# A change to a kernel

A Trainium2 kernel in raw Bass. Each change is traced through the code before it is run; then its result is given, and at the end why.

## The inputs

From the reference program:

~~~python
D_MODEL = 1024
BATCH = 1
SEQ = 128
DEPTH = 1
DEC_BATCH = 1
DEC_SEQ = 512
PAST_LEN = 128
GRID_W = 64
HEAD_DIM = 64
N_Q_HEADS = 8
N_KV_HEADS = 2
GQA_GROUP = N_Q_HEADS // N_KV_HEADS
D_ATTN = N_Q_HEADS * HEAD_DIM
D_KV = N_KV_HEADS * HEAD_DIM
RWKV_HEAD = 64
N_RWKV_HEADS = 8
D_RWKV = N_RWKV_HEADS * RWKV_HEAD
DECAY_LORA = 32
AAA_LORA = 32
GATE_LORA = 96
D_RWKV_IN = 3 * D_RWKV + 2 * DECAY_LORA + 2 * AAA_LORA + GATE_LORA
D_IN = D_ATTN + 2 * D_KV + D_RWKV_IN
D_MIX = D_ATTN + D_RWKV
RWKV_SPLITS = [D_RWKV, 2 * D_RWKV, 3 * D_RWKV, 3 * D_RWKV + 2 * DECAY_LORA, 3 * D_RWKV + 2 * DECAY_LORA + 2 * AAA_LORA]
N_GROUPS = 4
EXPERTS_PER_GROUP = 4
N_EXPERTS = N_GROUPS * EXPERTS_PER_GROUP
TOP_K_FINE = 2
D_EXPERT = 512
Q_BLOCK = 128
ROPE_THETA = 10000.0
NORM_EPS = 1e-6
GN_EPS = 64e-5
DECAY_SCALE = 0.6065306597
kernel_name = 'hymba_gqa_rwkv7_hmoe_diffusion_step'
~~~

The reference program's inputs, by name, type and shape:

~~~text
x_prompt: float32 [1, 128, 1024]
x_sample: float32 [1, 512, 1024]
cache_k: float32 [1, 1, 128, 2, 64]
cache_v: float32 [1, 1, 128, 2, 64]
state_rwkv: float32 [1, 1, 2, 8, 64, 64]
c: float32 [1, 1024]
c_ctx: float32 [1024]
w_mod: float32 [1, 1024, 6144]
b_mod: float32 [1, 6144]
norm1_g: float32 [1, 1024]
norm2_g: float32 [1, 1024]
w_in: float32 [1, 1024, 2528]
mu_shift: float32 [1, 2, 1760]
q_norm_g: float32 [1, 64]
k_norm_g: float32 [1, 64]
w0: float32 [1, 2, 512]
w_lora_up: float32 [1, 2, 32, 512]
a0: float32 [1, 2, 512]
a_lora_up: float32 [1, 2, 32, 512]
g_lora_up: float32 [1, 96, 512]
k_k: float32 [1, 512]
k_a: float32 [1, 512]
r_k: float32 [1, 8, 64]
ln_x_g: float32 [1, 512]
ln_x_b: float32 [1, 512]
w_out: float32 [1, 1024, 1024]
router_c: float32 [1, 1024, 4]
router_c_b: float32 [1, 4]
router_f: float32 [1, 1024, 16]
router_f_b: float32 [1, 16]
exp_gate: float32 [1, 16, 1024, 512]
exp_up: float32 [1, 16, 1024, 512]
exp_down: float32 [1, 16, 512, 1024]
~~~

## The kernel

This version passes the check below. Parts that the changes do not touch are left out, as marked.

~~~python
from contextlib import ExitStack
import numpy as np
import concourse.bass as bass
from concourse import mybir
F32 = mybir.dt.float32
I32 = mybir.dt.int32
ACT = mybir.ActivationFunctionType
ALU = mybir.AluOpType
AX = mybir.AxisListType
P = 128
D = 1024
KT = D // P
T_CTX, T_LAT = 128, 512
T = T_CTX + T_LAT
NTT = T // P
# ... lines 16 to 29 left out
NG, EPG, NE = 4, 4, 16
# ... lines 31 to 33 left out
FIXED = (1, 0)
# ... lines 35 to 106 left out
class Chain:
    def __init__(self, eng, sem):
        self.eng, self.sem, self.n = eng, sem, 0
    def __call__(self, ins):
        self.n += 1
        ins.then_inc(self.sem, 1)
        self.eng.wait_ge(self.sem, self.n)
def build(nc, x_prompt, x_sample, cache_k, cache_v, state_rwkv, c, c_ctx, w_mod, b_mod, norm1_g, norm2_g, w_in,
          mu_shift, q_norm_g, k_norm_g, w0, w_lora_up, a0, a_lora_up, g_lora_up, k_k, k_a, r_k, ln_x_g, ln_x_b,
          w_out, router_c, router_c_b, router_f, router_f_b, exp_gate, exp_up, exp_down, consts,
          y_prompt, y_sample, new_cache_k, new_cache_v, new_state):
    ctx = ExitStack()
    with ctx:
# ... lines 120 to 126 left out
        ps = ctx.enter_context(nc.psum_tensor("ps", [P, 8, 512], F32))
# ... lines 128 to 162 left out
        router = take(KT, NG + NE)
        rbias = take(NG + NE)
        ssq, rstd = take(NTT), take(NTT)
# ... lines 166 to 256 left out
        small = [
# ... lines 258 to 264 left out
            (router[:, :, 0:NG], router_c[0].rearrange("(k p) n -> p k n", p=P)),
            (router[:, :, NG:], router_f[0].rearrange("(k p) n -> p k n", p=P)),
            (rbias[:, 0:NG], router_c_b[0].partition_broadcast(P)),
            (rbias[:, NG:], router_f_b[0].partition_broadcast(P)),
# ... lines 269 to 274 left out
        with nc.Block() as block:
# ... lines 276 to 330 left out
            def _(act):
# ... lines 332 to 346 left out
                def deviation(tt):
# ... lines 348 to 350 left out
                    act.activation(rstd[:, tt:tt + 1], ssq[:, tt:tt + 1], ACT.Sqrt).then_inc(std_ok, 1)
# ... lines 352 to 420 left out
            def _(dve):
# ... lines 422 to 439 left out
                def scaled(tt):
# ... lines 441 to 445 left out
                    ch(dve.reciprocal(rstd[:, one], rstd[:, one]))
                    ch(dve.scalar_tensor_tensor(xs[:, tt, :], xs[:, tt, :], rstd[:, one], gain1[:, cc, :],
# ... lines 448 to 472 left out
                for z in range(2):
                    for m, lo, hi in ((P, 0, NET - 1), (GATE_LORA, NET - 1, NET)):
                        ins = dve.tensor_tensor(mu_c0[0:m, lo:hi], mu_c0[0:m, lo:hi], mu[0:m, z, lo:hi], ALU.subtract)
                        ch(ins) if z == 0 or lo == 0 else ins.then_inc(mu_ready, 1)
# ... lines 477 to 483 left out
                def turned_heads(tt):
# ... lines 485 to 503 left out
                    for k in range(4):
                        ins = dve.tensor_tensor(o4[:, :, k, :], x4[:, :, k ^ 1, :],
                                                s4[:, k, :].unsqueeze(1).to_broadcast([P, 10, 16]), ALU.mult)
                    ch(ins)
# ... lines 508 to 512 left out
                for n, e in enumerate(E_ORDER):
# ... lines 514 to 516 left out
                    for k, off in ((0, 0), (1, 2)):
                        for (a, b), base in (((0, T_CTX), 0), ((T_CTX, T), T_CTX + 1)):
                            ins = dve.scalar_tensor_tensor(o[:, a:b], r_[:, base + off:base + off + b - a],
                                                           mu[0:m, k, e:e + 1], o[:, a:b], ALU.mult, ALU.add)
                            if k == 1 and a:
                                ins.then_inc(shift_ok, 1)
                            else:
                                ch(ins)
# ... lines 525 to 531 left out
                    for J in ROW_AT.get(n, ()):
# ... lines 533 to 537 left out
                        ins = dve.tensor_tensor(row, ps[0:2, 6, :], brow2[0:2, J % 2, :], ALU.add)
                        if J not in (4, 5):
                            ins.then_inc(row_ok, 1)
                            continue
                        ins.then_inc(row_tmp, 1)
# ... lines 543 to 1173 left out
        with nc.Block() as block:
# ... lines 1175 to 1223 left out
            def _(pe):
# ... lines 1225 to 1235 left out
                def inner(s):
# ... lines 1237 to 1240 left out
                    for p in range(2):
                        for j in range(NC4):
                            h = p * NC4 + j
                            for z in range(2):
                                X = (T1 if z == 0 else T2)[g % 2]
# ... lines 1246 to 1523 left out
                            dve.tensor_tensor(ya, ya, rows(ps, q)[:, BY, :].rearrange("q (h n) -> q h n", n=C), ALU.add).then_inc(y_ok[z], 1)
        HALF = NC4 * T
        rwT, yn = view(CB, NC4, T), view(CB + HALF, NCH, NC4, C)
        catT = [attnX, rwT]
        WOUT = CHM
        h2 = [view(P + D, D), view(P, D), view(CB + HALF + 2 * D, D), view(CB + HALF + D, D), view(CB + HALF, D)]
        XS = 53000 - NTT * D
        xs2 = view(XS, NTT, D)
        gate2 = view(XS - 2 * D, 2, D)
        RING, PIECE = XS - 2 * D - 9 * KT * FE, KT * FE
        h2T = view(CB + HALF + 3 * D, 2, 4, P)
        def h2T_of(tt, k4):
            return h2T[:, tt % 2] if k4 else rwT[:, :, tt * P:(tt + 1) * P]
        assert YACC + NCH * NC4 * C <= XS - 2 * D and RING >= CB + HALF
        wg = [view(RING + j * PIECE, KT, FE) for j in (1, 7, 5)]
        wu = [view(RING + j * PIECE, KT, FE) for j in (2, 3, 6)]
        wd = [view(RING + j * PIECE, 4, D) for j in (8, 4, 0)]
        assert CB + HALF + 4 * D <= RING + PIECE and CB + 2 * HALF <= RING + PIECE and RING + 3 * PIECE <= CHM
        assert CHM + 2 * KT * 512 <= RING + 6 * PIECE and CHM + (NCH + 4) * CHUNK + HALF <= RING + 8 * PIECE
        ld_g, ld_u, ld_d = ([sem(f"{n}_{u}") for u in range(3)] for n in ("ld_gate_w", "ld_up_w", "ld_down_w"))
        ld_xg, y_st = [sem("ld_xg_0"), sem("ld_xg_1")], sem("y_stored")
        def gate_of(e):
            return exp_gate[0][bass.ds(e, 1)].squeeze(0).rearrange("(p k) n -> p k n", p=P)
        def up_of(e):
            return exp_up[0][bass.ds(e, 1)].squeeze(0).rearrange("(p k) n -> p k n", p=P)
        def down_of(e):
            return exp_down[0][bass.ds(e, 1)].squeeze(0).rearrange("(p k) n -> p k n", p=P)
        def expert_at(eng, n):
            return eng.value_load(plan_i[0:1, n:n + 1], min_val=0, max_val=NE - 1)
        def row_at(eng, n):
            return eng.value_load(plan_i[0:1, NE + n:NE + n + 1], min_val=0, max_val=(NE - 1) * T)
        xg = [view(P, D), view(CB + D, D)]
        SEGS = [[] for _ in range(NR)]
        FIRST_ROUND, LAST_ROUND = [], []
        for n in range(NE):
            at, to = sum(CAPQ[:n]), sum(CAPQ[:n + 1])
            FIRST_ROUND.append(at // 4)
            LAST_ROUND.append((to - 1) // 4)
            for r in range(at // 4, (to - 1) // 4 + 1):
                lo, hi = max(at, 4 * r), min(to, 4 * r + 4)
                SEGS[r].append((n, lo - 4 * r, lo - at, hi - lo))
        def load_rows(eng, r):
            for n, c0, q0, nq in SEGS[r]:
                if n < len(FIXED):
                    src = xg_d[FIXED[n] * T + QROWS * q0:FIXED[n] * T + QROWS * (q0 + nq), :]
                else:
                    src = xg_d[bass.ds(row_at(eng, n) + QROWS * q0, QROWS * nq), :]
                eng.dma_start(xg[r % 2][QROWS * c0:QROWS * (c0 + nq)], src).then_inc(ld_xg[r % 2], 16)
        def rows_landed(r):
            return 16 * sum(len(SEGS[i]) for i in range(r % 2, r + 1, 2))
        lv = [LORA_AT]
        def small_view(*shape):
            v = view(lv[0], *shape)
            lv[0] += int(np.prod(shape))
            assert lv[0] <= LORA_AT + 4 * D_RWKV
            return v
        gmean, gvar = small_view(NCH * NC4), small_view(NCH * NC4)
        logits = small_view(NTT, NG + NE)
        mxc, m2c, gsum, m1f, m2f, e2 = (small_view(NTT) for _ in range(6))
        eqc, ghot, expc, lsel, eq1, hot1, l2, hot2 = (small_view(NTT, 4) for _ in range(8))
        prod = small_view(NTT, NE)
        route_w, shift_w = view(COND_AT, 2, KT, NG + NE), view(lv[0], 2, KT, NG + NE)
        E12, prod2 = small_view(2, NTT, NE), small_view(2, NTT, NE)
        mod_cols, base, ssq_half = small_view(2, 2, KT), small_view(2, NG + NE), small_view(2)
        Msum, posn = small_view(NTT, NE), small_view(NTT, NE)
        offs = small_view(NTT + 1, NE)
        cnt, ntile, incl, one16, spare = (small_view(NE) for _ in range(5))
        key, rank, over, capE, outE, ovsum, ovpos = (small_view(NE) for _ in range(7))
        sq, sq2 = small_view(NE, NE), small_view(NE, NE)
        plan_f, over_f = small_view(2, NE), small_view(1 + 2 * NOV)
        back_f, limit_f = small_view(2, NTT), small_view(2, NTT)
        (ld_x5, ld_m2, ld_g2b, bl_ok, gm_ok, gsq_ok, gv_ok,
         gs_ok, yn_ok, yT_mm, g_mm, cat_ok, mix_mm, x2_ok, ss_ok, v2_ok, sd2_ok, h2_ok, h2T_mm, h2T_ok, lg_mm,
         ec_ok, ex_ok, d2_ok, e2_ok, m_ok, rank_mm, slot_ok, table_ok, dve5, act5) = (sem(n) for n in (
             "ld_x5", "ld_mods2", "ld_gate2", "bl_ok", "gm_ok", "gsq_ok", "gv_ok",
             "gs_ok", "yn_ok", "yT_mm", "g_mm", "cat_ok", "mix_mm", "x2_ok",
             "ss_ok", "v2_ok", "sd2_ok", "h2_ok", "h2T_mm", "h2T_ok", "lg_mm",
             "ec_ok", "ex_ok", "d2_ok", "e2_ok", "m_ok", "rank_mm", "slot_ok", "table_ok", "dve5", "act5"))
# ... lines 1602 to 1608 stand in the diff
            @block.sync
            def _(sp):
                load_wout(sp, 1)
                for tt in range(NTT):
                    src_x = x_prompt[0] if tt == 0 else x_sample[0, (tt - 1) * P:tt * P, :]
                    sp.dma_start(xs2[:, tt, :], src_x).then_inc(ld_x5, 16)
                for a, i in enumerate((2, 1)):
                    for cc in range(2):
                        sp.dma_start(mod_cols[:, a, cc, :], mod_d[cc, D * i:D * (i + 1)].rearrange("(k p) -> p k", p=P),
                                     allow_slow_non_contiguous=True).then_inc(ld_cols, 16)
                for i, dst, done in ((2, gain2, ld_m2), (1, shift2, ld_m2), (3, gate2, ld_g2b)):
                    for cc in range(2):
                        sp.dma_start(dst[:, cc, :], mod_d[cc, D * i:D * (i + 1)].partition_broadcast(P)).then_inc(done, 16)
                sp.dma_start(wu[0], exp_up[0, FIXED[0]].rearrange("(p k) n -> p k n", p=P)).then_inc(ld_u[0], 16)
                sp.wait_ge(cat_ok, NTT)
                sp.dma_start(wg[0], exp_gate[0, FIXED[0]].rearrange("(p k) n -> p k n", p=P)).then_inc(ld_g[0], 16)
                sp.dma_start(wd[0], exp_down[0, FIXED[0]].rearrange("(p k) n -> p k n", p=P)).then_inc(ld_d[0], 16)
                sp.wait_ge(mix_mm, 2 * NTT - 1)
# ... lines 1627 to 1633 stand in the diff
                for b, (t0, t1) in enumerate(BATCHES):
                    pool.wait_ge(slot_ok, b + 1)
                    for tt in range(t0, t1):
                        for r in range(2):
                            pool.indirect_dma_start(
                                out=xg_d, out_offset=bass.IndirectOffsetOnAxis(ap=slot_i[:, r * NTT + tt:r * NTT + tt + 1], axis=0),
                                in_=h2[tt], in_offset=None).then_inc(scattered[b], 16)
            @block.scalar
            def _(act):
                def square(tt):
                    act.wait_ge(gm_ok, tt + 1)
                    act.activation(yn[:, 2 * tt:2 * tt + 2], yacc[:, 2 * tt:2 * tt + 2], ACT.Square).then_inc(gsq_ok, 1)
                def root(tt):
                    act.wait_ge(gv_ok, tt + 1)
                    gv = gvar[:, 8 * tt:8 * tt + 8]
                    act.activation(gv, gv, ACT.Sqrt).then_inc(gs_ok, 1)
                square(0)
                square(1)
                root(0)
                act.wait_ge(ld_bo, 64)
                for c4 in range(NC4):
                    ins = act.activation(bonus2[:, c4, :], bonus2[:, c4, :], ACT.Identity, bias=lnbv[:, c4:c4 + 1])
                ins.then_inc(bl_ok, 1)
                for tt in range(2, NTT):
                    square(tt)
                    root(tt - 1)
                root(NTT - 1)
                def x2_turned(tt):
                    act.wait_ge(h2T_mm, 2 * tt + 1)
                    act.activation(h2T_of(tt, 0), ps[:, 6, :].rearrange("p (k t) -> p k t", t=P), ACT.Copy).then_inc(h2T_ok, 1)
                    if tt < NTT - 1:
                        act.wait_ge(h2T_mm, 2 * tt + 2)
                        act.activation(h2T_of(tt, 1), ps[:, 7, :].rearrange("p (k t) -> p k t", t=P), ACT.Copy).then_inc(h2T_ok, 1)
                def root_square(tt):
                    act.wait_ge(v2_ok, tt + 1)
                    act.activation(rstd[:, tt:tt + 1], ssq[:, tt:tt + 1], ACT.Sqrt).then_inc(sd2_ok, 1)
                def sum_squares(tt):
                    act.wait_ge(x2_ok, tt + 1)
                    act.activation(h2[tt], xs2[:, tt, :], ACT.Square, accum_out=ssq[:, tt:tt + 1]).then_inc(ss_ok, 1)
                    root_square(tt)
                def half_squares(tt, half):
                    if half:
                        act.wait_ge(x2_ok, tt + 1)
                    else:
                        act.wait_ge(x2a_ok, 1)
                    cols = slice(512 * half, 512 * half + 512)
                    act.activation(h2[tt][:, cols], xs2[:, tt, cols], ACT.Square, accum_out=ssq_half[:, half:half + 1]).then_inc(ss_ok, 1)
                sum_squares(0)
                sum_squares(1)
                x2_turned(0)
                sum_squares(2)
                x2_turned(1)
                x2_turned(2)
                sum_squares(3)
                x2_turned(3)
                half_squares(4, 0)
                x2_turned(4)
                half_squares(4, 1)
                root_square(4)
                act.wait_ge(ec_ok, len(BATCHES))
                act.activation(expc, expc, ACT.Exp).then_inc(ex_ok, 1)
                act.wait_ge(d2_ok, len(BATCHES))
                act.activation(e2, e2, ACT.Exp).then_inc(e2_ok, 1)
                for b, (t0, t1) in enumerate(BATCHES):
                    act.wait_ge(scattered[b], 32 * (t1 - t0))
                load_rows(act, 0)
                act.wait_ge(table_ok, 1)
                load_rows(act, 1)
            @block.tensor
            def _(pe):
                def turn(tt):
                    pe.wait_ge(yn_ok, tt + 1)
                    if tt >= 2:
                        pe.wait_ge(cat_ok, tt - 1)
                    heads = yn[:, 2 * tt:2 * tt + 2].rearrange("p a b c -> p (a b c)")
                    for c4 in range(NC4):
                        mm = pe.transpose(ps[:, tt % 2, c4 * P:(c4 + 1) * P], heads[:, c4 * P:(c4 + 1) * P], ident)
                    mm.then_inc(yT_mm, 1)
                    for c4 in range(NC4):
                        mm = pe.matmul(ps[:, 6 + tt % 2, c4 * P:(c4 + 1) * P], glora[0:GATE_LORA, c4 * P:(c4 + 1) * P],
                                       gate_in[0:GATE_LORA, tt * P:(tt + 1) * P], start=True, stop=True)
                    mm.then_inc(g_mm, 1)
                def mix_half(tt, half, k4):
                    b = 2 + 2 * (tt % 2) + half
                    for j in range(NC4):
                        mm = pe.matmul(ps[:, b, :], catT[k4][:, j, tt * P:(tt + 1) * P], wout[:, half, NC4 * k4 + j, :],
                                       start=(k4 == 0 and j == 0), stop=(k4 == 1 and j == NC4 - 1))
                    if k4:
                        mm.then_inc(mix_mm, 1)
                def mix_attn(tt):
                    if tt >= 2:
                        pe.wait_ge(x2_ok, tt - 1)
                    for half in range(2):
                        mix_half(tt, half, 0)
                def mix_rwkv(tt):
                    pe.wait_ge(cat_ok, tt + 1)
                    for half in range(2):
                        mix_half(tt, half, 1)
                def x2_turn(tt, halves=(0, 1)):
                    if tt == 0:
                        pe.wait_ge(cat_ok, NTT)
                    elif 0 in halves:
                        pe.wait_ge(h2T_ok, 2 * tt)
                    for half in halves:
                        if tt < NTT - 1 or half:
                            pe.wait_ge(x2_ok, tt + 1)
                        else:
                            pe.wait_ge(x2a_ok, 1)
                        for k in range(4):
                            mm = pe.transpose(ps[:, 6 + half, k * P:(k + 1) * P], xs2[:, tt, (4 * half + k) * P:(4 * half + k + 1) * P], ident)
                        mm.then_inc(h2T_mm, 1)
                def base_logits():
                    pe.wait_ge(rw_ok, 1)
                    pe.wait_ge(cat_ok, NTT)
                    pe.matmul(ps[:, 1, 160:160 + 2 * KT * (NG + NE)], ones, shift_w.rearrange("p c k n -> p (c k n)"),
                              start=True, stop=True).then_inc(base_mm, 1)
                def route_logits(tt):
                    cc = 0 if tt == 0 else 1
                    pe.wait_ge(rw_ok, 2)
                    for k in range(KT):
                        if tt < NTT - 1 or k < 4:
                            pe.wait_ge(h2T_ok, 2 * tt + 1 + k // 4)
                        else:
                            pe.wait_ge(h2c_ok, 1)
                        mm = pe.matmul(ps[:, 0 if tt < 3 else 1, tt * 32:tt * 32 + NG + NE], h2T_of(tt, k // 4)[:, k % 4, :],
                                       route_w[:, cc, k, :], start=(k == 0), stop=(k == KT - 1))
                    mm.then_inc(lg_mm, 1)
                def ranks(b, t0, t1):
                    pe.wait_ge(m_ok, b + 1)
                    pe.wait_ge(x2_ok, NTT - 1)
                    n, at = (t1 - t0) * NE, rank_at(b)
                    chosen = Msum[:, t0:t1, :].rearrange("p t e -> p (t e)")
                    pe.matmul(ps[:, 4 + b % 2, at:at + n], stricttri, chosen, start=True, stop=True)
                    pe.matmul(ps[:, 4 + b % 2, at + P:at + P + n], ones, chosen, start=True, stop=True).then_inc(rank_mm, 1)
                pe.wait_ge(ld_at, 64)
                pe.wait_ge(ld_wout[0], 192)
                mix_half(0, 0, 0)
                mix_half(1, 0, 0)
                turn(0)
                turn(1)
                pe.wait_ge(ld_wout[1], 48)
                mix_half(0, 1, 0)
                mix_half(1, 1, 0)
                mix_rwkv(0)
                turn(2)
                mix_rwkv(1)
                turn(3)
                mix_attn(2)
                turn(4)
                mix_rwkv(2)
                base_logits()
                x2_turn(0)
                mix_attn(3)
                route_logits(0)
                x2_turn(1)
                mix_rwkv(3)
                route_logits(1)
                x2_turn(2)
                pe.wait_ge(x2_ok, 3)
# ... lines 1793 to 1806 stand in the diff
            @block.vector
            def _(dve):
                ch = Chain(dve, dve5)
                def bc(v, n):
                    return v.unsqueeze(2).to_broadcast([P, v.shape[1], n])
                def tile_of(v, tt):
                    return v[:, 2 * tt:2 * tt + 2].rearrange("p a b c -> p (a b) c")
                def centre(tt):
                    ya, gm = tile_of(yacc, tt), gmean[:, 8 * tt:8 * tt + 8]
                    ch(dve.tensor_reduce(gm, ya, AX.X, ALU.add))
                    ch(dve.tensor_scalar(gm, gm, 1.0 / C, None, ALU.mult))
                    dve.tensor_tensor(ya, ya, bc(gm, C), ALU.subtract).then_inc(gm_ok, 1)
                def spread(tt):
                    gv = gvar[:, 8 * tt:8 * tt + 8]
                    dve.wait_ge(gsq_ok, tt + 1)
                    ch(dve.tensor_reduce(gv, tile_of(yn, tt), AX.X, ALU.add))
                    dve.tensor_scalar(gv, gv, 1.0 / C, GN_EPS, ALU.mult, ALU.add).then_inc(gv_ok, 1)
                def scaled(tt):
                    gv = gvar[:, 8 * tt:8 * tt + 8]
                    dve.wait_ge(gs_ok, tt + 1)
                    ch(dve.reciprocal(gv, gv))
                    dve.tensor_tensor(tile_of(yn, tt), tile_of(yacc, tt), bc(gv, C), ALU.mult).then_inc(yn_ok, 1)
                def by_c4(v):
                    return v.rearrange("p (a t) -> p a t", t=P)
                def cat(tt):
                    tok = slice(tt * P, (tt + 1) * P)
                    t5 = rwT[:, :, tok]
                    dve.wait_ge(yT_mm, tt + 1)
                    ch(dve.tensor_tensor(t5, by_c4(ps[:, tt % 2, :]), bc(lngv, P), ALU.mult))
                    if tt == 0:
                        dve.wait_ge(bl_ok, 1)
                    ch(dve.tensor_tensor(t5, t5, bonus2[:, :, tok], ALU.add))
                    dve.wait_ge(g_mm, tt + 1)
                    dve.tensor_tensor(t5, t5, by_c4(ps[:, 6 + tt % 2, :]), ALU.mult).then_inc(cat_ok, 1)
                def routing_weights():
                    dve.wait_ge(ld_cols, 64)
                    for cc in range(2):
                        ins = dve.tensor_tensor(shift_w[:, cc], router, mod_cols[:, 1, cc].unsqueeze(2).to_broadcast([P, KT, NG + NE]), ALU.mult)
                    ins.then_inc(rw_ok, 1)
                    for cc in range(2):
                        ins = dve.tensor_tensor(route_w[:, cc], router, mod_cols[:, 0, cc].unsqueeze(2).to_broadcast([P, KT, NG + NE]), ALU.mult)
                    ins.then_inc(rw_ok, 1)
                def base_row():
                    dve.wait_ge(base_mm, 1)
                    both = ps[:, 1, 160:160 + 2 * KT * (NG + NE)].rearrange("p (c k n) -> p c n k", c=2, k=KT)
                    for cc in range(2):
                        ins = dve.tensor_reduce(base[:, cc], both[:, cc], AX.X, ALU.add)
                    ch(ins)
                    ch(dve.tensor_tensor(base, base, rbias.unsqueeze(1).to_broadcast([P, 2, NG + NE]), ALU.add))
                def residual(tt, halves=(0, 1)):
                    cc = 0 if tt == 0 else 1
                    dve.wait_ge(ld_x5, 16 * NTT)
                    if tt == 0:
                        dve.wait_ge(ld_g1, 64)
                    b = 2 + 2 * (tt % 2)
                    for half in halves:
                        cols = slice(512 * half, 512 * half + 512)
                        dve.wait_ge(mix_mm, 2 * tt + 1 + half)
                        ch(dve.tensor_tensor(h2[tt][:, cols], ps[:, b + half, :], gate1[:, cc, cols], ALU.mult))
                        ins = dve.tensor_tensor(xs2[:, tt, cols], xs2[:, tt, cols], h2[tt][:, cols], ALU.add)
                        if half or tt == NTT - 1:
                            ins.then_inc(x2_ok if half else x2a_ok, 1)
                def scale_of(tt):
                    if tt < NTT - 1:
                        dve.wait_ge(ss_ok, tt + 1)
                    else:
                        dve.wait_ge(ss_ok, NTT + 1)
                        ch(dve.tensor_tensor(ssq[:, tt:tt + 1], ssq_half[:, 0:1], ssq_half[:, 1:2], ALU.add))
                    dve.tensor_scalar(ssq[:, tt:tt + 1], ssq[:, tt:tt + 1], 1.0 / D, EPS, ALU.mult, ALU.add).then_inc(v2_ok, 1)
                    dve.wait_ge(sd2_ok, tt + 1)
                    ch(dve.reciprocal(rstd[:, tt:tt + 1], rstd[:, tt:tt + 1]))
                def turned_half(tt):
                    dve.wait_ge(h2T_mm, 2 * tt + 2)
                    dve.tensor_copy(h2T_of(tt, 1), ps[:, 7, :].rearrange("p (k t) -> p k t", t=P)).then_inc(h2c_ok, 1)
                def normed(tt):
                    cc = 0 if tt == 0 else 1
                    ch(dve.scalar_tensor_tensor(h2[tt], xs2[:, tt, :], rstd[:, tt:tt + 1], gain2[:, cc, :], ALU.mult, ALU.mult))
                    dve.tensor_tensor(h2[tt], h2[tt], shift2[:, cc, :], ALU.add).then_inc(h2_ok, 1)
                def first_max(hot, eq, vals, mx, m2):
                    n = vals.shape[1]
                    ch(dve.tensor_reduce(mx, vals, AX.X, ALU.max))
                    ch(dve.tensor_tensor(eq, vals, bc(mx, 4), ALU.is_equal))
                    ch(dve.tensor_tensor(eq, eq, cst("prio").unsqueeze(1).to_broadcast([P, n, 4]), ALU.mult))
                    ch(dve.tensor_reduce(m2, eq, AX.X, ALU.max))
                    ch(dve.tensor_tensor(hot, eq, bc(m2, 4), ALU.is_equal))
                def choose(b, t0, t1):
                    n, ts = t1 - t0, slice(t0, t1)
                    dve.wait_ge(lg_mm, t1)
                    for tt in range(t0, t1):
                        ins = dve.scalar_tensor_tensor(logits[:, tt], ps[:, 0 if tt < 3 else 1, tt * 32:tt * 32 + NG + NE], rstd[:, tt:tt + 1],
                                                       base[:, 0 if tt == 0 else 1], ALU.mult, ALU.add)
                    ch(ins)
                    lc = logits[:, ts, 0:NG]
                    first_max(ghot[:, ts], eqc[:, ts], lc, mxc[:, ts], m2c[:, ts])
                    dve.tensor_tensor(expc[:, ts], lc, bc(mxc[:, ts], 4), ALU.subtract).then_inc(ec_ok, 1)
                    by_group = logits[:, ts, NG:].rearrange("p t (g e) -> p t g e", g=NG)
                    picked = ghot[:, ts].unsqueeze(3).to_broadcast([P, n, NG, EPG])
                    ch(dve.tensor_tensor(prod[:, ts].rearrange("p t (g e) -> p t g e", g=NG), by_group, picked, ALU.mult))
                    ch(dve.tensor_reduce(lsel[:, ts], prod[:, ts].rearrange("p t (g e) -> p t e g", g=NG), AX.X, ALU.add))
                    first_max(hot1[:, ts], eq1[:, ts], lsel[:, ts], m1f[:, ts], m2c[:, ts])
                    ch(dve.scalar_tensor_tensor(l2[:, ts], hot1[:, ts], -BIG, lsel[:, ts], ALU.mult, ALU.add))
                    first_max(hot2[:, ts], eq1[:, ts], l2[:, ts], m2f[:, ts], m2c[:, ts])
                    dve.tensor_tensor(e2[:, ts], m2f[:, ts], m1f[:, ts], ALU.subtract).then_inc(d2_ok, 1)
                    for r, hot in ((0, hot1), (1, hot2)):
                        ins = dve.tensor_tensor(E12[:, r, ts].rearrange("p t (g e) -> p t g e", g=NG),
                                                hot[:, ts].unsqueeze(2).to_broadcast([P, n, NG, EPG]), picked, ALU.mult)
                    ch(ins)
                    dve.tensor_tensor(Msum[:, ts], E12[:, 0, ts], E12[:, 1, ts], ALU.add).then_inc(m_ok, 1)
                def place_rows(b, t0, t1):
                    n, ts = t1 - t0, slice(t0, t1)
                    dve.wait_ge(rank_mm, b + 1)
                    at, bank = rank_at(b), ps[:, 4 + b % 2]
                    for tt in range(t0, t1):
                        ch(dve.tensor_tensor(offs[:, tt + 1], offs[:, tt], bank[:, at + P + (tt - t0) * NE:at + P + (tt - t0 + 1) * NE], ALU.add))
                    ch(dve.tensor_tensor(posn[:, ts], bank[:, at:at + n * NE].rearrange("p (t e) -> p t e", e=NE), offs[:, ts], ALU.add))
                    ch(dve.tensor_tensor(prod2[:, :, ts], E12[:, :, ts], posn[:, ts].unsqueeze(1).to_broadcast([P, 2, n, NE]), ALU.mult))
                    ch(dve.tensor_reduce(slot_f[:, :, ts], prod2[:, :, ts], AX.X, ALU.add))
                    dve.tensor_copy(slot_i[:, :].rearrange("p (r t) -> p r t", r=2)[:, :, ts], slot_f[:, :, ts]).then_inc(slot_ok, 1)
                centre(0)
                centre(1)
                spread(0)
                centre(2)
                scaled(0)
                spread(1)
                centre(3)
                scaled(1)
                cat(0)
                spread(2)
                centre(4)
                scaled(2)
                cat(1)
                spread(3)
                scaled(3)
                cat(2)
                spread(4)
                scaled(4)
                routing_weights()
                residual(0)
                dve.wait_ge(ld_m2, 64)
                scale_of(0)
                normed(0)
                cat(3)
                residual(1)
                cat(4)
                scale_of(1)
                normed(1)
                ch(dve.memset(one16, 1.0))
                ch(dve.tensor_copy(offs[:, 0], cst("expert_row")))
                residual(2)
                base_row()
# ... lines 1957 to 1972 stand in the diff
                ch(dve.tensor_tensor(cnt, offs[:, NTT], cst("expert_row"), ALU.subtract))
                ch(dve.scalar_tensor_tensor(key, cnt, 16.0, cst("tie"), ALU.mult, ALU.add))
                ch(dve.tensor_tensor(sq, key.unsqueeze(1).to_broadcast([P, NE, NE]), key.unsqueeze(2).to_broadcast([P, NE, NE]), ALU.is_gt))
                ch(dve.tensor_reduce(rank, sq, AX.X, ALU.add))
                ch(dve.tensor_tensor(sq, rank.unsqueeze(1).to_broadcast([P, NE, NE]),
                                     cst("rank_of").unsqueeze(2).to_broadcast([P, NE, NE]), ALU.is_equal))
                ch(dve.tensor_tensor(sq, sq, cst("tile_iota").unsqueeze(1).to_broadcast([P, NE, NE]), ALU.mult))
                ch(dve.tensor_reduce(plan_f[:, 0], sq, AX.X, ALU.add))
                ch(dve.tensor_scalar(plan_f[:, 1], plan_f[:, 0], float(T), None, ALU.mult))
                dve.tensor_copy(plan_i[:, :], plan_f.rearrange("p a n -> p (a n)")).then_inc(table_ok, 1)
        yo, hid, xgT, sg, hidT = view(CB, D), view(CB + 2 * D, FE), view(P + D, KT, P), view(P + 2 * D, FE), view(LORA_AT + 4 * D_RWKV, 4, P)
        assert CB + 2 * D + FE <= RING and P + 2 * D + FE <= _CONST["prio"][0] and lv[0] <= LORA_AT + 4 * D_RWKV
        (xgT_mm, xgT_ok, g6_mm, u6_mm, sg_ok, hsg_ok, hid_ok, hT6_mm, hT6_ok, y6_mm, yo_a, yo_v) = (sem(n) for n in (
            "xgT_mm", "xgT_ok", "gate_mm", "up_mm", "sig6_ok", "gsig_ok", "hid_ok", "hidT_mm", "hidT_ok", "down_mm",
            "yo_act", "yo_dve"))
        over_ok, dve6 = sem("over_ok"), sem("dve6")
        (o_rows, o_gate, o_up, o_down, o_xt, o_xo, o_gm, o_um, o_sg, o_hs, o_hid, o_ht, o_ho, o_ym, o_ya, o_yv, o_st) = (sem(n) for n in (
            "o_rows", "o_gate_w", "o_up_w", "o_down_w", "o_turned", "o_turn_ok", "o_gate_mm", "o_up_mm", "o_sig", "o_gsig", "o_hid",
            "o_hid_mm", "o_hidT", "o_down_mm", "o_y_act", "o_y_dve", "o_stored"))
        GA, UP, XT0, HT, Y0 = 0, 1, 2, 4, 5
        OSLOT = NE % 3
        def tiles_of(r):
            if len(SEGS[r]) == 1:
                return [(0, P, SEGS[r][0][0])]
            w = 64 if SEGS[r][0][3] == 2 else 32
            return [(QROWS * c, w, n) for n, c0, _, nq in SEGS[r] for c in range(c0, c0 + nq, w // QROWS)]
        def n_over(eng):
            return eng.value_load(over_i[0:1, 0:1], min_val=0, max_val=NOV)
        with nc.Block() as block:
            @block.sync
            def _(sp):
# ... lines 2004 to 2009 stand in the diff
                    r = LAST_ROUND[n - 3]
                    e = expert_at(sp, n)
                    if k == 0:
                        sp.wait_ge(g6_mm, r + 1)
                        sp.dma_start(wg[n % 3], gate_of(e)).then_inc(ld_g[n % 3], 16)
                    elif k == 1:
                        sp.wait_ge(u6_mm, r + 1)
                        sp.dma_start(wu[n % 3], up_of(e)).then_inc(ld_u[n % 3], 16)
                    else:
                        sp.wait_ge(y6_mm, r + 1)
                        sp.dma_start(wd[n % 3], down_of(e)).then_inc(ld_d[n % 3], 16)
                sp.wait_ge(over_ok, 1)
                more = n_over(sp)
                with sp.If(more > 0):
                    held = LAST_ROUND[NE - 3]
                    sp.wait_ge(g6_mm, held + 1)
                    sp.wait_ge(u6_mm, held + 1)
                    sp.wait_ge(y6_mm, held + 1)
                    with sp.Fori(0, NOV) as j:
                        with sp.If(j < more):
                            e = sp.value_load(over_i[0:1, bass.ds(j + 1, 1)], min_val=0, max_val=NE - 1)
                            sp.wait_ge(o_gm, j + 1)
                            sp.dma_start(wg[OSLOT], gate_of(e)).then_inc(o_gate, 16)
                            sp.wait_ge(o_um, j + 1)
                            sp.dma_start(wu[OSLOT], up_of(e)).then_inc(o_up, 16)
                            sp.wait_ge(o_ym, j + 1)
                            sp.dma_start(wd[OSLOT], down_of(e)).then_inc(o_down, 16)
            @block.tensor
            def _(pe):
                def x_turn(r):
                    pe.wait_ge(ld_xg[r % 2], rows_landed(r))
                    for k in range(KT):
                        mm = pe.transpose(ps[:, XT0 + k // 4, (k % 4) * P:(k % 4 + 1) * P], xg[r % 2][:, k::KT], ident)
                    mm.then_inc(xgT_mm, 1)
                def gate_up(r):
                    pe.wait_ge(xgT_ok, r + 1)
                    for w, b, landed_, done in ((wg, GA, ld_g, g6_mm), (wu, UP, ld_u, u6_mm)):
                        for n, _, q0, _ in SEGS[r]:
                            if q0 == 0:
                                pe.wait_ge(landed_[n % 3], 16 * (n // 3 + 1))
                        for k in range(KT):
                            for c, m, n in tiles_of(r):
                                mm = pe.matmul(ps[c:c + m, b, :], xgT[:, k, c:c + m], w[n % 3][:, k, :], start=(k == 0), stop=(k == KT - 1))
                        mm.then_inc(done, 1)
                def h_turn(r):
                    pe.wait_ge(hid_ok, r + 1)
                    for k in range(4):
                        mm = pe.transpose(ps[:, HT, k * P:(k + 1) * P], hid[:, k::4], ident)
                    mm.then_inc(hT6_mm, 1)
                def down(r):
                    for n, _, q0, _ in SEGS[r]:
                        if q0 == 0:
                            pe.wait_ge(ld_d[n % 3], 16 * (n // 3 + 1))
                    pe.wait_ge(hT6_ok, r + 1)
                    if r:
                        pe.wait_ge(yo_a, r)
                        pe.wait_ge(yo_v, r)
                    for half in range(2):
                        for k in range(4):
                            for c, m, n in tiles_of(r):
                                mm = pe.matmul(ps[c:c + m, Y0 + half, :], hidT[:, k, c:c + m], wd[n % 3][:, k, half * 512:(half + 1) * 512],
                                               start=(k == 0), stop=(k == 3))
                    mm.then_inc(y6_mm, 1)
                x_turn(0)
                gate_up(0)
                x_turn(1)
                h_turn(0)
                for r in range(1, NR):
                    gate_up(r)
                    if r + 1 < NR:
                        x_turn(r + 1)
                    down(r - 1)
                    h_turn(r)
                down(NR - 1)
                pe.wait_ge(over_ok, 1)
                more = n_over(pe)
                with pe.If(more > 0):
# ... lines 2087 to 2090 left out
                    with pe.Fori(0, NOV) as j:
                        with pe.If(j < more):
# ... lines 2093 to 2111 left out
                            for half in range(2):
                                for k in range(4):
                                    mm = pe.matmul(ps[:, Y0 + half, :], hidT[:, k, :], wd[OSLOT][:, k, half * 512:(half + 1) * 512],
# ... lines 2115 to 2302 left out
_INS = ['x_prompt', 'x_sample', 'cache_k', 'cache_v', 'state_rwkv', 'c', 'c_ctx', 'w_mod', 'b_mod', 'norm1_g',
        'norm2_g', 'w_in', 'mu_shift', 'q_norm_g', 'k_norm_g', 'w0', 'w_lora_up', 'a0', 'a_lora_up', 'g_lora_up',
        'k_k', 'k_a', 'r_k', 'ln_x_g', 'ln_x_b', 'w_out', 'router_c', 'router_c_b', 'router_f', 'router_f_b',
        'exp_gate', 'exp_up', 'exp_down']
# ... lines 2307 to 2325 left out
~~~

## The check

Each version is built for the chip and then run in the instruction-level simulator with its race detector on. The run must end, and the outputs must be finite and agree with the reference within bounds. A version can fail by a data race, a semaphore race, a deadlock, NaN or inf, wrong values, a read of memory that it has not written, or a refusal by the build. The simulator fills memory that was never written with NaN and refuses most reads of bytes that still belong to an earlier tile. The race detector takes semaphore waits and drains, with what follows from them, as order. Queue order serves between TensorE's matmuls and transposes, except in the row-tile case below; on another engine it does not order a compute instruction's write after an earlier compute instruction's read, whatever the distance. It also counts as data races, when nothing orders them, two engines on one PSUM bank and 32-partition quadrant, reads included; two matmuls from different row tiles of one tiling mode into one bank and quadrant; and two Pool instructions in which different Q7 cores both read or both write the same 16 partitions, the cores being counted from each operand's start partition. A wait on an engine's compute instruction covers its earlier compute instructions. Most reads of SBUF or PSUM bytes last written under another tensor's name are refused, padding included.

## Change 1, to the kernel above

~~~diff
--- before.py
+++ after.py
@@ -1602,7 +1602,7 @@
         scattered = [sem("scattered_0"), sem("scattered_1")]
         scattered.append(sem("scattered_2"))
         ld_cols, rw_ok, base_mm, x2a_ok, h2c_ok = sem("ld_mod_columns"), sem("route_w_ok"), sem("base_mm"), sem("x2_half_ok"), sem("turned_half_ok")
-        BATCHES = ((0, 3), (3, 4), (4, NTT))
+        BATCHES = ((0, 2), (2, 4), (4, NTT))
         def rank_at(b):
             return 2 * P if b == 2 else 0
         with nc.Block() as block:
@@ -1627,7 +1627,6 @@
                 sp.dma_start(wg[1], exp_gate[0, FIXED[1]].rearrange("(p k) n -> p k n", p=P)).then_inc(ld_g[1], 16)
                 sp.wait_ge(mix_mm, 2 * NTT)
                 sp.dma_start(wu[1], exp_up[0, FIXED[1]].rearrange("(p k) n -> p k n", p=P)).then_inc(ld_u[1], 16)
-                sp.dma_start(wd[1], exp_down[0, FIXED[1]].rearrange("(p k) n -> p k n", p=P)).then_inc(ld_d[1], 16)
                 sp.wait_ge(ld_g2b, 32)
             @block.gpsimd
             def _(pool):
@@ -1793,14 +1792,14 @@
                 mix_half(4, 0, 0)
                 route_logits(2)
                 x2_turn(3)
+                ranks(0, 0, 2)
                 mix_half(4, 1, 0)
                 route_logits(3)
                 pe.wait_ge(cat_ok, NTT)
                 mix_half(4, 0, 1)
-                ranks(0, 0, 3)
                 mix_half(4, 1, 1)
                 x2_turn(4, (0,))
-                ranks(1, 3, 4)
+                ranks(1, 2, 4)
                 x2_turn(4, (1,))
                 route_logits(4)
                 ranks(2, 4, NTT)
@@ -1957,16 +1956,16 @@
                 scale_of(2)
                 normed(2)
                 residual(3)
+                choose(0, 0, 2)
                 scale_of(3)
                 normed(3)
-                choose(0, 0, 3)
-                choose(1, 3, 4)
+                place_rows(0, 0, 2)
+                choose(1, 2, 4)
                 residual(4, (0,))
-                place_rows(0, 0, 3)
                 residual(4, (1,))
                 turned_half(4)
                 scale_of(4)
-                place_rows(1, 3, 4)
+                place_rows(1, 2, 4)
                 choose(2, 4, NTT)
                 normed(4)
                 place_rows(2, 4, NTT)
@@ -2004,6 +2003,7 @@
                 e = expert_at(sp, 2)
                 sp.dma_start(wg[2], gate_of(e)).then_inc(ld_g[2], 16)
                 sp.dma_start(wu[2], up_of(e)).then_inc(ld_u[2], 16)
+                sp.dma_start(wd[1], exp_down[0, FIXED[1]].rearrange("(p k) n -> p k n", p=P)).then_inc(ld_d[1], 16)
                 sp.dma_start(wd[2], down_of(e)).then_inc(ld_d[2], 16)
                 order = sorted((3 * FIRST_ROUND[n] + (0, 1, 5)[k], n, k) for n in range(3, NE) for k in range(3))
                 for _, n, k in order:
~~~

### Trace

1. The hunks in order.
 - `BATCHES`: (0,3),(3,4),(4,5) becomes (0,2),(2,4),(4,5). It drives the Pool scatter, the ACT waits on `scattered[b]`, and the counts for `ec_ok` and `d2_ok`.
 - First sync block: the load of `wd[1]` on `ld_d[1]` is removed.
 - PE: `ranks(0, 0, 2)` now stands after `x2_turn(3)`, before `mix_half(4, 1, 0)` and `route_logits(3)`. `ranks(1, 2, 4)` keeps its place. Touched: banks 4 and 5, `m_ok`, `rank_mm`.
 - DVE: `choose(0, 0, 2)` follows `residual(3)`; `place_rows(0, 0, 2)` and `choose(1, 2, 4)` follow `normed(3)`; `place_rows(1, 2, 4)` follows `scale_of(4)`. Touched: `logits`, `rstd`, banks 0, 1, 4, 5, `offs`, `slot_i`.
 - Second sync block: `wd[1]` is loaded between `wu[2]` and `wd[2]`.

2. Scatter counts. There are still three batches and three `scattered` semaphores. Batch 0 makes 2 x 2 = 4 DMAs, 64 increments, and `act.wait_ge(scattered[b], 32 * (t1 - t0))` asks 64. Batch 1 also gives 64, batch 2 gives 32. `ec_ok` and `d2_ok` still reach 3. Counts agree.

3. Does each scatter see its finished `h2`? Batch 0 needs `h2[0]` and `h2[1]`; `normed(0)` and `normed(1)` precede `place_rows(0, 0, 2)` by chained DVE work, and the `slot_ok` increment covers earlier instructions of the engine. Batch 1 needs `h2[2]` and `h2[3]`; `normed(2)` and `normed(3)` both precede `place_rows(1, 2, 4)`. Closed.

4. `wd[1]` load. `wd[1]` is ring piece 4; the neighbours in the queue are `wu[2]` (piece 6) and `wd[2]` (piece 0), so no bytes are shared. `ld_d[1]` gets its first 16 in the second block, and `down` waits `ld_d[n % 3] >= 16 * (n // 3 + 1)`, which is 16 for n = 1. The n = 4 load of the same slot waits `y6_mm` for `LAST_ROUND[1] + 1`, after that read. The write only moves later than where it was. Closed.

5. Can the new PE and DVE orders wait on each other? PE: `x2_turn(2)`, wait `x2_ok` 3, `mix_half(4, 0, 0)`, `route_logits(2)`, `x2_turn(3)` (needs `x2_ok` 4, from `residual(3)`), then `ranks(0)` needing `m_ok` 1. DVE: `residual(3)` needs `mix_mm` 8, given by `mix_rwkv(3)`, which is earlier on PE. `choose(0)` needs `lg_mm` 2, given by `route_logits(1)`, earlier too. `m_ok` 1 therefore comes. `scale_of(3)` needs `ss_ok` 4; ACT gives it after `x2_turned(2)`, which needs `h2T_mm` 6 from `x2_turn(2)`. `place_rows(0)` needs `rank_mm` 1. `choose(1)` needs `lg_mm` 4; `route_logits(3)` needs `h2T_ok` 8 from `x2_turned(3)`, with `h2T_mm` 8 from `x2_turn(3)`. `residual(4, (0,))` needs `mix_mm` 9, from `mix_half(4, 0, 1)`. `x2_turn(4, (0,))` needs `x2a_ok`, then `ranks(1)` needs `m_ok` 2, already issued by `choose(1)`. No cycle.

6. Rank banks. `ranks(0)` writes bank 4, columns 0..31 and 128..159. The last reader of bank 4 was `residual(3)` (b = 2 + 2*1 = 4), and `pe.wait_ge(x2_ok, NTT - 1)` is 4, which it raises. `ranks(1)` writes bank 5, freed by the same wait. While `place_rows(0)` reads bank 4, PE writes banks 3, 1, 2, 7 and 6, then bank 5. `ranks(2)` returns to bank 4 at column 256 but waits `m_ok` 3, from `choose(2)`, later than both earlier `place_rows`. Closed.

7. Logit banks. `route_logits(tt)` writes `ps[:, 0 if tt < 3 else 1, tt * 32:...]`: tiles 0, 1, 2 share bank 0 at columns 0, 32, 64, and tiles 3, 4 are in bank 1. Before the change `choose(0, 0, 3)` waited `lg_mm` 3, so every writer of bank 0 had finished. Now `dve.wait_ge(lg_mm, t1)` is `lg_mm >= 2`, and the loop reads `ps[:, 0, 0:20]` and `ps[:, 0, 32:52]`. May `route_logits(2)` be writing bank 0 at column 64 meanwhile?

8. Test from the DVE side: does another wait before that read cover `route_logits(2)`? `residual(3)` waits `mix_mm` 7 and 8, raised by `mix_rwkv(3)`, which stands before `route_logits(1)`. `scale_of(2)` waits `ss_ok` 3 and `sd2_ok` 3 from ACT; ACT there has only seen `h2T_mm` values up to tile 0. `base_mm` is older. None covers `route_logits(2)`.

9. Test from the PE side: does `route_logits(2)` wait for the read? It waits `rw_ok` 2 and `h2T_ok` 5 and 6, from ACT `x2_turned(2)`. That one waits `h2T_mm` 5 and 6 (PE's own `x2_turn(2)`) after `sum_squares(2)`, which needs `x2_ok` 3 and `v2_ok` 3. PE itself waits `x2_ok` 3 ahead of `mix_half(4, 0, 0)`. All of those DVE increments come from `residual(2)` and `scale_of(2)`, before `choose(0)`. The first wait that `choose(0)` feeds is `m_ok` 1 in `ranks(0)`, after `route_logits(2)`. The two are unordered.

10. Both sides use all 128 partitions, so bank and quadrant coincide although the columns differ. The Trainium skill's PSUM page states that two engines on one bank and quadrant collide whatever the address.

11. Bank 1 for comparison: `choose(1, 2, 4)` waits `lg_mm` 4 and reads tile 3. The next writer, `route_logits(4)`, comes after `ranks(1)` and its `m_ok` 2. `base_row` is ahead of `residual(3)`, whose `x2_ok` 4 gates `x2_turn(3)` and hence `route_logits(3)`. These are ordered.

12. Weighing: semaphore counts, progress and the weight load hold. The unordered pair is the DVE read of bank 0 in `choose(0, 0, 2)` against the PE writes of `route_logits(2)`. The detector works from order, so timing luck is unlikely to hide it. Columns are disjoint, so values would not be the first symptom. The forecast is a PSUM bank conflict reported as a data race.

Verdict before the run: it fails with a data race (chance of passing: 4 in 100).

### Result

The version failed with a data race.

~~~text
PsumBankConflict: PSUM bank conflict (core 0): PE WRITE(ps) and the earlier DVE READ(ps) both use PSUM bank 0, partitions 0-31, and nothing orders them: the earlier instruction is DVE instruction #618 and engine PE is only synchronized with DVE instructions through #609.
Prior Instruction I-6755 : DVE TensorScalarPtr out=[dt.float32@arena_set+3226:[[53000, 128], [1, 20]]] in=[dt.float32@ps_set+32:[[4096, 128], [1, 20]], dt.float32@arena_set+5872:[[53000, 128], [1, 1]], dt.float32@arena_set+3948:[[53000, 128], [1, 20]]] op0=AluOpType.mult reverse0=False op1=AluOpType.add reverse1=False apply_transpose=False is_tensor_scalar_addr=False is_scalar_tensor_tensor=True is_tensor_tensor_scan=False negate_second_output=False  update:S[dve5]++1
Current Instruction I-6477 :  PE Matmult wait:S[h2T_ok]>=5 out=[dt.float32@ps_set+64:[[4096, 128], [1, 20]]] in=[dt.float32@arena_set+6136:[[53000, 128], [1, 20]], dt.float32@arena_set+6616:[[53000, 128], [1, 128]]] start_tensor_calc=True stop_tensor_calc=False tile_size=(128, 128) tile_position=(0, 0) 
~~~

## Trying a fix

Steps 7 to 9 found it: DVE instruction #618 is the `logits` read of tile 0 in `choose(0, 0, 2)`, and the PE write at column 64 of bank 0 is `route_logits(2)`. PE knows DVE only through #609. The batch bounds moved while the bank split stayed at `tt < 3`.

~~~diff
--- before.py
+++ after.py
@@ -1755,5 +1755,5 @@
                         else:
                             pe.wait_ge(h2c_ok, 1)
-                        mm = pe.matmul(ps[:, 0 if tt < 3 else 1, tt * 32:tt * 32 + NG + NE], h2T_of(tt, k // 4)[:, k % 4, :],
+                        mm = pe.matmul(ps[:, 0 if tt < 2 else 1, tt * 32:tt * 32 + NG + NE], h2T_of(tt, k // 4)[:, k % 4, :],
                                        route_w[:, cc, k, :], start=(k == 0), stop=(k == KT - 1))
                     mm.then_inc(lg_mm, 1)
@@ -1893,5 +1893,5 @@
                     dve.wait_ge(lg_mm, t1)
                     for tt in range(t0, t1):
-                        ins = dve.scalar_tensor_tensor(logits[:, tt], ps[:, 0 if tt < 3 else 1, tt * 32:tt * 32 + NG + NE], rstd[:, tt:tt + 1],
+                        ins = dve.scalar_tensor_tensor(logits[:, tt], ps[:, 0 if tt < 2 else 1, tt * 32:tt * 32 + NG + NE], rstd[:, tt:tt + 1],
                                                        base[:, 0 if tt == 0 else 1], ALU.mult, ALU.add)
                     ch(ins)
~~~

Bank 0 then holds only tiles 0 and 1, both finished at `lg_mm` 2. Tile 2 takes columns 64 to 83 of bank 1, clear of tiles 3 and 4 and of the base columns from 160. The new risk is `base_row` reading bank 1, but `v2_ok` 3 from `scale_of(2)` follows it and precedes ACT's `h2T_ok` 5, which `route_logits(2)` awaits. `choose(1, 2, 4)` waits for `lg_mm` 4, and `m_ok` 2 holds back `route_logits(4)`. A pass is likely. Chance of passing: 92 in 100.

The patched version passed the check.

The pass confirms the bank split together with the moved batches, `ranks` calls and `wd[1]` load; no run tested these hunks alone, and the patched version was not run on a chip. One detail of the try is false: "the `logits` read of tile 0". The prior instruction reads `ps_set+32`, which is tile 1. The patch cures the fault, adds no wait and gives up no part of the change. No further place needs mending.

## Why change 1 failed

The rule is in the check and the Trainium skill's PSUM page: a TensorE write and a VectorE read in one bank and quadrant at once collide, even at disjoint columns. In the passing kernel `choose(0, 0, 3)` waited for `lg_mm` 3, so every writer of a logit tile in bank 0 had finished. On a chip the collision can occur whenever the two accesses overlap in time; this was not run.

The trace in hindsight. Steps 7, 8 and 10 hold and, with step 9, decided it. Steps 6 and 9 are each false in a detail. Step 9 says that all the DVE increments it names come from `residual(2)` and `scale_of(2)`, but `rw_ok` 2 comes from `routing_weights()`. That also precedes `choose(0, 0, 2)`, so the conclusion of the step stands. Step 6: "PE writes banks 3, 1, 2, 7 and 6, then bank 5". Recounted from the PE order: `mix_half(4, 1, 0)` bank 3, `route_logits(3)` bank 1, `mix_half(4, 0, 1)` bank 2, `mix_half(4, 1, 1)` bank 3, `x2_turn(4, (0,))` bank 6, `ranks(1, 2, 4)` bank 5, and only then `x2_turn(4, (1,))` bank 7. Of these, the writes to banks 6, 5 and 7 cannot run while `place_rows(0, 0, 2)` reads bank 4: `x2_turn(4, (0,))` waits for `x2a_ok` 1, which `residual(4, (0,))` raises after `place_rows(0, 0, 2)`. The conclusion on bank 4 stands. The pass of the patched version, which leaves the batches, the rank order and the `wd[1]` load as the change set them, supports steps 2 to 6 under the check.

To carry over. When batches are split so that a consumer waits for a smaller count, list every producer on another engine that may still be writing into the PSUM bank and quadrants it reads, disjoint columns included. When tiles are moved to another bank, check that bank's earlier readers as well.
